# Transformer trunk: gated FFNs, attention with pooling, and gated matrix-memory mixer

A Trainium2 kernel in raw Bass, and a series of changes to it. Each change is traced through the code, then its result is given.

The kernel runs a trunk of feed-forward blocks with an attention-and-pooling mixer and a four-head gated mixer between them, each engine following its own instruction stream. In `odd_mixer`, `core_items` numbers the matmul products that rotate through `PS[5]`, `PS[6]` and `PS[7]`; product `r` uses bank `5 + r % 3`, its reader waits for `item_done` to reach `r + 1`, and its reader's increment of `item_read[r % 3]` lets product `r + 3` take the bank. The numerator of a head accumulates in `PS[0]` to `PS[3]` and its denominator in `PS[4]`, and the scalar, vector and pool engines turn them into `YH` and `YL`. Several buffers share bytes: `VH` and `YH` lie over `XM`, `YL` lies over `XC`, and `BD0` lies over `TMP[:, 5:8, :]`. Every order between engines comes from a counted semaphore wait.

## The inputs

The reference program's inputs, by name, type and shape:

~~~text
x: float32 [1, 512, 1024]
rel_bias: float32 [32, 8]
norm_gains: float32 [2, 3, 1024]
ffn_w_gate: float32 [2, 2, 1024, 2816]
ffn_w_up: float32 [2, 2, 1024, 2816]
ffn_w_down: float32 [2, 2, 2816, 1024]
ev_w_in: float32 [1, 1024, 2048]
ev_q_gain: float32 [1, 64]
ev_k_gain: float32 [1, 64]
ev_pool_w: float32 [1, 4, 128, 128]
ev_pool_scale: float32 [1, 512]
ev_w_out: float32 [1, 1024, 1024]
od_w_in: float32 [1, 1024, 4096]
od_conv_w: float32 [1, 4, 2048]
od_conv_b: float32 [1, 2048]
od_wq: float32 [1, 512, 4, 4]
od_wk: float32 [1, 512, 4, 4]
od_wv: float32 [1, 512, 4, 4]
od_w_gates: float32 [1, 6144, 8]
od_b_gates: float32 [1, 8]
od_skip: float32 [1, 2048]
od_out_gain: float32 [1, 2048]
od_w_out: float32 [1, 2048, 1024]
~~~

## The kernel

This version passes the check below. Parts that the changes do not touch are left out, as marked.

~~~python
import math
from contextlib import ExitStack
import numpy as np
import concourse.bass as bass
from concourse import mybir
F32 = mybir.dt.float32
F32R = mybir.dt.float32r
ACT = mybir.ActivationFunctionType
ALU = mybir.AluOpType
P = 128
T = 512
DM = 1024
KX = DM // P
NFFN = 4
FF = 2816
FT = FF // P
SLOTS = 4
KMAX = 8
EPS = 1e-6
HA, EA = 8, 64
NG = 4
WINDOWS = (2, 4, 8, 16)
PAD = 16
PATTERNS = ((128, 1), (512, 4), (2048, 16))
BUCKETS, MAX_DISTANCE = 32, 2048
BW = T + P
NEG = -2.0 ** 100
HC = 4
INNER = 2 * DM
CT = INNER // P
HT_ = CT // HC
EC = INNER // HC
TAPS = 4
TT = T // P
FFN_QUADS = 17
Q_FFN = (0, 23, 40, 69)
Q_EIN, Q_EOUT = 17, 21
Q_OIN, Q_OOUT = 57, 65
Q_END = 86
GATE_UNIT = 8
C_NORM, C_CONV, C_CONVB, C_SKIP, C_GAIN, C_PSC, C_QG, C_KG, C_BG = 0, 48, 112, 128, 144, 160, 164, 165, 166
NPAR = 167
K_ID, K_ONE, K_HS, K_MASK, K_FIX, K_SEL, K_ROW = 0, 128, 256, 384, 416, 480, 516
NCST = 521
def t5_bucket(d):
    exact = BUCKETS // 2
    f = np.maximum(d.astype(np.float32), np.float32(1))
    large = exact + (np.log(f / exact) / np.float32(math.log(MAX_DISTANCE / exact)) * (BUCKETS - exact)).astype(np.int32)
    return np.where(d < exact, d, np.minimum(large, BUCKETS - 1))
# ... lines 50 to 78 left out
    pick = np.zeros((P, 8 * P), np.float32)
    pick[0:16] = np.concatenate([c[:, K_HS + 16 * m:K_HS + 16 * m + 16].T for m in range(8)], 1)
    return c, hot, pick
def core_items():
    items = []
    for h in range(HC):
        if h == 0:
            items.append((0, "A", 0))
        items += [(h, "q", c) for c in range(HT_)]
        items.append((h, "v", 0))
        if h:
            items.append((h - 1, "ms", 0))
        items += [(h, "v", c) for c in range(1, HT_)] + [(h, "M", 0), (h, "EM", 0)]
        items += [(h, "s", j) for j in range(TT)]
        if h + 1 < HC:
            items.append((h + 1, "A", 0))
    items.append((HC - 1, "ms", 0))
    return {item: r for r, item in enumerate(items)}
def trunk(nc, xT, par_d, cst_d, hot_d, relb_d, w3_d, wgr_d, poolw_d, pick_d, gu_d, down_d, down2_d, ein_d, eout_d, oin_d,
          oout_d, skew_d, out_d):
    ctx = ExitStack()
    with ctx:
        def sb(name, shape, dt=F32):
            return ctx.enter_context(nc.sbuf_tensor(name, shape, dt))
        def sem(name):
            return ctx.enter_context(nc.semaphore(name))
        X = sb("X", [P, KX, T])
        RSTD = sb("RSTD", [P, T])
        SQ = sb("SQ", [P, T])
        PAR = sb("PAR", [P, NPAR])
        CST = sb("CST", [P, NCST])
        W3 = sb("W3", [P, 5, CT, 4])
        WP = sb("WP", [P, 2 * CT, 2 * HC])
        EPST = sb("EPST", [P, 1])
        QG = sb("QG", [P, 1])
        ATT = sb("ATT", [P, 3, 4 * HA])
        ACOL = sb("ACOL", [P, TT, HC])
        WPS = sb("WPS", [P, 2 * CT, 4 * HC], F32R)
        SELR = sb("SELR", [P, HC + 1], F32R)
        RBH = sb("RBH", [P, HA], F32R)
        RBL = sb("RBL", [P, HA], F32R)
        def region(name, nbytes):
            base = nc.sbuf_base
            sb(name, [P, nbytes // 4])
            return base
        TB = T * 4
# ... lines 125 to 129 left out
        def at(name, shape, base, offset, dt=F32):
            return nc.alloc_sbuf_tensor_at(name, shape, dt, offset=base + offset)
        SB = KMAX * P * 4
        RAW = [at(f"RAW{s}", [P, KMAX * P], ring0, 2 * s * SB) for s in range(SLOTS)]
        LO = [at(f"LO{s}", [P, KMAX * P], ring0, 2 * s * SB, F32R) for s in range(SLOTS)]
        HI = [at(f"HI{s}", [P, KMAX * P], ring0, (2 * s + 1) * SB, F32R) for s in range(SLOTS)]
        TMP = at("TMP", [P, 8, T], tmp0, 0)
        XH = at("XH", [P, KX, T], xr0, 0, F32R)
        XL = at("XL", [P, KX, T], xr0, 8 * TB, F32R)
        HH = at("HH", [P, 8, T], hr0, 0, F32R)
        HL = at("HL", [P, 8, T], hr0, 8 * TB, F32R)
        STG = at("STG", [P, HA, BW], e0, 0)
        RELB = at("RELB", [P, HA], e0, 20480)
        HOT = at("HOT", [P, BW], e0, 20544)
        HOTR = at("HOTR", [P, BW], e0, 20544, F32R)
        QK = at("QK", [P, 8, T], e0, 0)
        SQB = at("SQB", [P, 8, T], e0, 8 * TB)
        V = SQB
        G = at("G", [P, HA, T], e0, 16 * TB)
        U = at("U", [P, NG, PAD + T], e0, 24 * TB)
        WSUM = at("WSUM", [P, 2, PAD + T], e0, 24 * TB + NG * (PAD + T) * 4)
        POOLW = at("POOLW", [P, NG, P], e0, 31 * TB)
        QZ = [at(f"QZ{half}", [P, 4, T], hr0, 8 * TB * half) for half in range(2)]
        ROWH = at("ROWH", [P, T], tmp0, 5 * TB, F32R)
        ROWL = at("ROWL", [P, T], tmp0, 6 * TB, F32R)
        PICK = at("PICK", [P, 8 * P], e0, 32 * TB)
        PICKR = at("PICKR", [P, 8 * P], e0, 32 * TB, F32R)
        WGR = at("WGR", [P, 3, CT, 4, 2 * HC], e0, 29 * TB)
        XM = at("XM", [P, CT, T], e0, 0)
        XC = at("XC", [P, CT, T], e0, CT * TB)
        MEM = at("MEM", [P, 2, T], e0, 2 * CT * TB, F32R)
        GXH = at("GXH", [P, 2, T], tmp0, 2 * TB, F32R)
        GXL = at("GXL", [P, 2, T], tmp0, 4 * TB, F32R)
        BD0 = at("BD0", [P, 3, HT_, P], tmp0, 5 * TB)
        YH = at("YH", [P, CT, T], e0, 0, F32R)
        YL = at("YL", [P, CT, T], e0, CT * TB, F32R)
        SZ = at("SZ", [P, CT, T], hr0, 0)
        Q = at("Q", [P, HT_, T], xr0, 0)
        AM = at("AM", [P, HT_, P], xr0, 4 * TB)
        AM0 = at("AM0", [P, HT_, P], tmp0, 2 * TB)
        PO = [0] + [sum(T - P * i for i in range(j)) for j in range(1, TT + 1)]
        PTL = at("PTL", [P, PO[TT]], xr0, 5 * TB, F32R)
        PTH = at("PTH", [P, PO[TT]], xr0, 8 * TB, F32R)
        VH = at("VH", [P, CT, T], e0, 0, F32R)
        VL = at("VL", [P, HT_, T], ring0, 6 * SB, F32R)
        BD = at("BD", [P, 3, HT_, P], xr0, 12 * TB)
        SQX = at("SQX", [P, T], xr0, 15 * TB)
        GT, SG, SR, HT = (TMP[:, 2 * i:2 * i + 2, :] for i in range(4))
        ident = CST[:, K_ID:K_ID + P]
        ones = CST[:, K_ONE:K_ONE + P]
        def par(col):
            return PAR[:, col:col + 1]
        PS = [ctx.enter_context(nc.psum_tensor(f"PS{b}", [P, T], F32)) for b in range(8)]
        AUX = PS[4]
# ... lines 184 to 218 left out
        ITEM = core_items()
        OUT_BANKS = (4, 6, 7, 5)
        ROWS = [(hp, i, half) for hp in range(HA // 2) for i in range(TT) for half in range(2)]
        POOL_AT = {8 + 5 * g: g for g in range(NG)}
        def read_out(eng, item):
            r = ITEM[item]
            eng.wait_ge(item_read[r % 3], r // 3 + 1)
        def read_through(eng, item):
            for r in range(ITEM[item] - 2, ITEM[item] + 1):
                eng.wait_ge(item_read[r % 3], r // 3 + 1)
        def walk_ffn(eng, step):
            with eng.Fori(0, 2) as third:
                for lq in range(6):
                    step(third, lq, False)
            for lq in range(5):
                step(2, lq, True)
        def is_gate_up(lq, last):
            return lq < (3 if last else 4)
# ... lines 237 to 239 left out
            def load(q, j, src):
                sp.wait_ge(unit_done, 4 * q + j - 3)
                sp.dma_start(RAW[j][:, 0:src.shape[1]], src).then_inc(weights_in[j], 16)
# ... lines 243 to 262 left out
            def projection(q0, n, src, after):
                with sp.Fori(1, n) as i:
                    for j in range(SLOTS):
                        load(q0 + i, j, src[i * 4 + j])
                for j in range(SLOTS):
                    if q0 == Q_OIN and j == 3:
                        sp.wait_ge(num_done, HC)
                    load(q0 + n, j, after[j])
# ... lines 271 to 302 left out
        def _(pe):
            def unit(q, j, kt, hi, lo, order=None, ready=None, bank=None):
                bank = j if bank is None else bank
                pe.wait_ge(lo_ready, 4 * q + j + 1)
                pe.wait_ge(bank_free, 4 * q + j + 1)
                products(j, bank, order or list(range(kt)), 0, kt, hi, lo, ready)
# ... lines 309 to 319 left out
            def xh(k):
                return XH[:, k, :]
            def xl(k):
                return XL[:, k, :]
            def x_tile_ready(r):
                return lambda k: pe.wait_ge(xl_ready, 8 * r + k + 1)
            def two_units(q, ready):
                for n0, n1 in ((0, KX - 1), (KX - 1, KX)):
                    for j in range(2):
                        pe.wait_ge(lo_ready, 4 * q + j + 1)
                        pe.wait_ge(bank_free, 4 * q + j + 1)
                        products(j, j, list(range(KX)), n0, n1, xh, xl, ready if j == 0 else None)
            def norm(r):
                if r == 0:
                    pe.wait_ge(cst_in, 16)
                pe.wait_ge(sq_ready, 8 * r + 8)
                pe.matmul(AUX[:], ones, SQ[:], start=True, stop=True).then_inc(norm_sum, 1)
# ... lines 337 to 371 left out
            def even_mixer():
# ... lines 373 to 407 left out
                def scores(a):
# ... lines 409 to 416 left out
                    pe.matmul(PS[a % 2][:, 0:n], QZ[half][:, hp, i * P:i * P + P], QK[:, 4 + hp, 0:n],
                              start=True, stop=True).then_inc(s_done, 1)
                def turn(a):
                    _, i, _ = ROWS[a]
# ... lines 421 to 442 left out
                def pool_group(g):
                    pe.wait_ge(diff_ready, g + 1)
                    if g == 0:
                        pe.wait_ge(qk_normed, 8)
                    if g >= 2:
                        pe.wait_ge(pool_lo, g - 1)
                    pe.matmul(PS[4 + g % 2][:], POOLW[:, g, :], U[:, g, PAD:], start=True,
                              stop=True).then_inc(pool_mm, 1)
                for a in range(len(ROWS) + 3):
                    if a < len(ROWS):
# ... lines 453 to 459 left out
                def mixed_ready(k):
                    pe.wait_ge(pool_lo if k >= 4 else attn_lo, k % 4 + 1)
# ... lines 462 to 465 left out
            def odd_mixer():
# ... lines 467 to 469 left out
                for j in range(1, SLOTS):
                    unit(q0, j, KX, xh, xl)
                def bank(item):
                    r = ITEM[item]
                    if r >= 3:
                        pe.wait_ge(item_read[r % 3], r // 3)
                    return PS[5 + r % 3]
                def joined(h):
                    pe.wait_ge(bd_ready, h + 1)
                    ps = bank((h, "A", 0))
                    for c in range(HT_):
                        last = pe.matmul(ps[:, c * P:c * P + P], (BD if h else BD0)[:, 0, c, :],
                                         (BD if h else BD0)[:, 1, c, :], start=True, stop=True)
                    last.then_inc(item_done, 1)
                for u in range(4, 2 * CT):
                    unit(q0 + u // 4, u % 4, KX, xh, xl)
# ... lines 486 to 493 left out
                    if z == 8:
                        pe.wait_ge(gate_rows, 1)
                        pe.matmul(PS[5][0:32 + HC, :], CST[:, K_SEL:K_SEL + 32 + HC], TMP[:, 2, :], start=True,
                                  stop=True).then_inc(fg_rows, 1)
                    if z == 13:
                        pe.wait_ge(a_rows, 1)
# ... lines 500 to 506 left out
                def mean_square(h):
                    ps = bank((h, "ms", 0))
                    pe.wait_ge(ssq_step, 3 * h + 3)
                    pe.matmul(ps[:], ones, SQ[:], start=True, stop=True).then_inc(item_done, 1)
                pe.wait_ge(acol_ready, 1)
                for h in range(HC):
                    read_through(pe, (h, "A", 0))
                    for c in range(HT_):
                        ps = bank((h, "q", c))
                        pe.matmul(ps[:], (AM if h else AM0)[:, c, :], XC[:, HT_ * h + c, :], start=True, stop=True).then_inc(item_done, 1)
                    for c in range(HT_):
                        ps = bank((h, "v", c))
                        for j in range(TT):
                            last = pe.matmul(ps[:, j * P:j * P + P], XM[:, HT_ * h + c, j * P:j * P + P],
                                             (BD if h else BD0)[:, 2, c, :], start=True, stop=True)
                        last.then_inc(item_done, 1)
                        if h and c == 0:
                            mean_square(h - 1)
                    if h == 0:
                        pe.wait_ge(mem_lo, 1)
                        pe.wait_ge(sel_ready, 1)
                    pick = SELR[:, h:h + 1].to_broadcast([P, P])
                    for n, name in enumerate(("M", "EM")):
                        ps = bank((h, name, 0))
                        pe.matmul(ps[:], pick, MEM[:, n, :], start=True, stop=True).then_inc(item_done, 1)
                    read_through(pe, (h, "q", HT_ - 1))
                    for j in range(TT):
                        ps = bank((h, "s", j))
                        for c in range(HT_):
                            last = pe.matmul(ps[:, 0:T - P * j], XC[:, HT_ * h + c, j * P:j * P + P], Q[:, c, j * P:],
                                             start=(c == 0), stop=(c == HT_ - 1))
                        last.then_inc(item_done, 1)
                    if h:
                        pe.wait_ge(num_read, HT_ * h)
                    else:
                        pe.wait_ge(bank_free, 4 * Q_OOUT + 4)
                    one = SELR[:, HC:HC + 1].to_broadcast([P, P])
                    for j in range(TT):
                        pe.wait_ge(ptl_ready, TT * h + j + 1)
                        pth, ptl = PTH[:, PO[j]:PO[j + 1]], PTL[:, PO[j]:PO[j + 1]]
                        keys, end = slice(j * P, j * P + P), j == TT - 1
                        for c in range(HT_):
                            vh = VH[:, HT_ * h + c, keys]
                            pe.matmul(PS[c][:, j * P:], vh, pth, start=(j == 0), stop=False)
                            pe.matmul(PS[c][:, j * P:], vh, ptl, start=False, stop=False)
                            pe.matmul(PS[c][:, j * P:], VL[:, c, keys], pth, start=False, stop=end)
                        pe.matmul(PS[4][:, j * P:], one, pth, start=(j == 0), stop=False)
                        last = pe.matmul(PS[4][:, j * P:], one, ptl, start=False, stop=end)
                        if j == 1 and h + 1 < HC:
                            joined(h + 1)
                    last.then_inc(num_done, 1)
                def y_tile_ready(half):
                    return lambda k: pe.wait_ge(yl_ready, 8 * half + k + 1)
                for half in range(2):
                    for q in range(2):
                        first = half == 0 and q == 0
                        for j in range(SLOTS):
                            if first and j == 0:
                                pe.wait_ge(den_abs, HC)
                            if first and j == 3:
                                read_out(pe, (HC - 1, "ms", 0))
                            if half == 0 and q == 1 and j == 0:
                                pe.wait_ge(num_read, CT)
                            unit(Q_OOUT + 2 * half + q, j, KX, lambda k: YH[:, 8 * half + k, :],
                                 lambda k: YL[:, 8 * half + k, :], bank=OUT_BANKS[j] if first else None,
# ... lines 572 to 581 left out
        def _(act):
            steps = [0]
            def link(ins):
                steps[0] += 1
                ins.then_inc(scalar_step, 1)
                act.wait_ge(scalar_step, steps[0])
            def split_hi(q, j, kt):
                act.wait_ge(weights_in[j], 16 * (q + 1))
                act.activation(HI[j][:, 0:kt * P], RAW[j][:, 0:kt * P], ACT.Copy).then_inc(hi_ready, 1)
            def gain_tile(r, m):
                act.activation(XH[:, m, :], X[:, m, :], ACT.Copy, scale=par(C_NORM + 8 * r + m)).then_inc(xh_ready, 1)
            def square_tile(r, m):
                if 8 * r + m >= 2:
                    act.wait_ge(sq_ready, 8 * r + m - 1)
                act.activation(GT[:, m % 2, :], X[:, m, :], ACT.Square).then_inc(sqt_ready, 1)
            def norm(r):
                act.wait_ge(norm_sum, r + 1)
                act.activation(RSTD[:], AUX[:], ACT.Sqrt, scale=1.0 / DM, bias=EPST[:]).then_inc(std_ready, 1)
            def residual_tile(q, j, r, m):
                if r is not None:
                    act.wait_ge(bank_free, 4 * q + j + 5)
                    gain_tile(r, m)
                    square_tile(r, m)
# ... lines 605 to 631 left out
            def even_mixer():
# ... lines 633 to 655 left out
                def exponentials(a):
                    _, i, _ = ROWS[a]
                    n = (i + 1) * P
                    act.wait_ge(s_shift, a + 1)
                    if a >= 3:
                        act.wait_ge(pt_done, a - 2)
                    act.activation(TMP[:, 2 + a % 3, 0:n], TMP[:, a % 2, 0:n], ACT.Exp, scale=-1.0,
                                   bias=ATT[:, 0, a:a + 1], accum_out=ATT[:, 1, a:a + 1]).then_inc(p_exp, 1)
                def turned(a):
                    _, i, _ = ROWS[a]
                    n = (i + 1) * P
                    act.wait_ge(pt_done, a + 1)
                    if a >= 3:
                        act.wait_ge(pv_done, a - 2)
                    act.activation(TMP[:, 5 + a % 3, 0:n], PS[2 + a % 2][:, 0:n], ACT.Copy).then_inc(pt_ready, 1)
                for a in range(len(ROWS) + 5):
# ... lines 672 to 677 left out
                    if a - 2 in POOL_AT:
                        g = POOL_AT[a - 2]
                        act.wait_ge(pool_mm, g + 1)
                        act.activation(HH[:, 4 + g, :], PS[4 + g % 2][:], ACT.Copy,
                                       scale=par(C_PSC + g)).then_inc(pool_hi, 1)
                    if a >= 12 and (a - 12) % 8 == 0:
                        hp = (a - 12) // 8
# ... lines 685 to 690 left out
            def odd_mixer():
                def silu_conv(c):
                    act.wait_ge(conv_step, 3 * c + 3)
                    act.activation(XC[:, c, :], XC[:, c, :], ACT.Silu).then_inc(xc_ready, 1)
                def gates():
                    act.wait_ge(gate_sum, 2 * CT)
                    act.wait_ge(mem_clear, 1)
                    act.activation(TMP[0:4 * HC, 2, :], AUX[0:4 * HC, :], ACT.Identity,
                                   bias=PAR[0:4 * HC, C_BG:C_BG + 1]).then_inc(gate_rows, 1)
                def log_sigmoid():
                    act.wait_ge(fg_rows, 1)
                    act.activation(TMP[0:HC, 3, :], PS[5][32:32 + HC, :], ACT.Abs).then_inc(fg_abs, 1)
                    act.wait_ge(fg_abs, 1)
                    link(act.activation(TMP[0:HC, 3, :], TMP[0:HC, 3, :], ACT.Exp, scale=-1.0))
                    act.activation(TMP[0:HC, 3, :], TMP[0:HC, 3, :], ACT.Ln, bias=ones[0:HC, 0:1]).then_inc(log_rows, 1)
                def read(h, name, c, out, **kw):
                    r = ITEM[(h, name, c)]
                    act.wait_ge(item_done, r + 1)
                    ins = act.activation(out, PS[5 + r % 3][:], ACT.Copy, **kw)
                    ins.then_inc(item_read[r % 3], 1)
                    return r
                act.wait_ge(cst_in, 16)
                act.activation(SELR[:], CST[:, K_ROW:K_ROW + HC + 1], ACT.Copy).then_inc(sel_ready, 1)
                for lq in range(8):
                    for j in range(SLOTS):
# ... lines 716 to 724 left out
                        if c < CT:
                            if c == 13:
                                act.wait_ge(prep_ready, 2)
                            act.activation(XC[:, c, :], XM[:, c, :], ACT.Identity, scale=par(C_CONV + 3 * CT + c),
                                           bias=par(C_CONVB + c)).then_inc(tap0, 1)
                        else:
                            act.activation(SZ[:, c - CT, :], GT[:, c % 2, :], ACT.Silu).then_inc(sz_ready, 1)
# ... lines 732 to 741 left out
                            log_sigmoid()
                        if c == CT + 14:
                            act.wait_ge(mem_lo, 1)
                            read(0, "A", 0, AM0[:], scale=EC ** -0.5)
                        if c == CT + 12:
                            act.wait_ge(m_rows, 1)
                            link(act.activation(TMP[0:HC, 3, :], TMP[0:HC, 3, :], ACT.Exp, scale=-1.0))
                            for n in range(2):
                                act.activation(MEM[0:HC, n, :], TMP[0:HC, 2 + n, :], ACT.Copy).then_inc(mem_hi, 1)
                def finish_y(h):
                    for c in range(HT_):
                        act.wait_ge(y_ready, HT_ * h + c + 1)
                        act.activation(YH[:, HT_ * h + c, :], TMP[:, 2 + c, :], ACT.Copy).then_inc(yh_ready, 1)
                def root(h):
                    read_out(act, (h, "ms", 0))
                    act.activation(RSTD[:], RSTD[:], ACT.Sqrt).then_inc(tstd_ready, 1)
                def square_numerator(h, c):
                    if c == 3:
                        act.wait_ge(ssq_step, 3 * h + 1)
                    act.activation((SQ[:], SQX[:], TMP[:, 6, :], SQX[:])[c], PS[c][:], ACT.Square).then_inc(num_sq, 1)
                for h in range(HC):
                    for c in range(HT_):
                        if h:
                            square_numerator(h - 1, c)
                        read(h, "q", c, Q[:, c, :])
                    if h >= 2:
                        finish_y(h - 2)
                    for c in range(HT_):
                        r = ITEM[(h, "v", c)]
                        act.wait_ge(item_done, r + 1)
                        act.activation(VH[:, HT_ * h + c, :], PS[5 + r % 3][:], ACT.Copy).then_inc(vh_ready, 1)
                    if h:
                        root(h - 1)
                    read(h, "M", 0, TMP[:, 6, :])
                    read_out(act, (h, "M", 0))
                    for j in range(TT + 2):
                        if j >= 2:
                            read_out(act, (h, "s", j - 2))
                            act.activation(PTH[:, PO[j - 2]:PO[j - 1]], TMP[:, j % 2, 0:T - P * (j - 2)],
                                           ACT.Copy).then_inc(pth_ready, 1)
                        if j == TT or j == TT + 1:
                            continue
                        n = TT * h + j
                        if n >= 2:
                            act.wait_ge(ptl_ready, n - 1)
                        act.activation(TMP[:, j % 2, 0:T - P * j], TMP[:, 6, j * P:], ACT.Exp, scale=-1.0,
                                       bias=ACOL[:, j, h:h + 1]).then_inc(wt_exp, 1)
                    if h + 1 < HC:
                        read(h + 1, "A", 0, AM[:], scale=EC ** -0.5)
                    act.wait_ge(num_done, h + 1)
                    act.activation(RSTD[:], PS[4][:], ACT.Abs).then_inc(den_abs, 1)
                for c in range(HT_):
                    square_numerator(HC - 1, c)
                finish_y(HC - 2)
                root(HC - 1)
                split_hi(Q_OOUT, 3, 8)
                finish_y(HC - 1)
                for lq in range(4):
                    for j in range(SLOTS):
                        residual_tile(Q_OOUT + lq, j, 5 if lq >= 2 else None, 4 * (lq % 2) + j)
                        split_hi(Q_OOUT + lq + 1, j, 8)
            act.wait_ge(small_ready, 1)
            act.activation(ATT[:, 0, 0:1], EPST[:], ACT.Copy)
            act.wait_ge(par_in, 16)
            split_hi(0, 0, 8)
            for m in range(KX):
# ... lines 808 to 830 left out
        def _(dve):
            steps = [0]
            def link(ins):
                steps[0] += 1
                ins.then_inc(vector_step, 1)
                dve.wait_ge(vector_step, steps[0])
            def split_lo(q, j, kt):
                dve.wait_ge(hi_ready, 4 * q + j + 1)
                dve.tensor_tensor(LO[j][:, 0:kt * P], RAW[j][:, 0:kt * P], HI[j][:, 0:kt * P].bitcast(F32),
                                  ALU.subtract).then_inc(lo_ready, 1)
            def new_x_tile(r, m):
                dve.wait_ge(xh_ready, 8 * r + m + 1)
                dve.scalar_tensor_tensor(XL[:, m, :], X[:, m, :], par(C_NORM + 8 * r + m), XH[:, m, :].bitcast(F32),
                                         ALU.mult, ALU.subtract).then_inc(xl_ready, 1)
            def norm(r):
                dve.wait_ge(std_ready, r + 1)
                dve.reciprocal(RSTD[:], RSTD[:]).then_inc(rstd_ready, 1)
                dve.wait_ge(rstd_ready, r + 1)
            def scaled(q, j, out):
                dve.wait_ge(unit_done, 4 * q + j + 1)
                dve.tensor_tensor(out, PS[j][:], RSTD[:], ALU.mult).then_inc(bank_free, 1)
            def residual_tile(q, j, r, m, factor, bank=None):
                dve.wait_ge(unit_done, 4 * q + j + 1)
                dve.scalar_tensor_tensor(X[:, m, :], PS[j if bank is None else bank][:], factor, X[:, m, :], ALU.mult,
                                         ALU.add).then_inc(bank_free, 1)
                if r is not None:
                    new_x_tile(r, m)
            def ffn(f, q0, r, after):
                def step(third, lq, last):
                    q = q0 + 6 * third + lq
                    for j in range(SLOTS):
                        if is_gate_up(lq, last):
# ... lines 863 to 865 left out
                            else:
                                dve.wait_ge(sr_ready, 22 * f + 8 * third + (m + 1))
                                dve.wait_ge(unit_done, 4 * q + j + 1)
                                dve.tensor_tensor(HT[:, m % 2, :], PS[j][:], SR[:, m % 2, :],
                                                  ALU.mult).then_inc(bank_free, 1)
                        else:
                            residual_tile(q, j, r if last else None, 4 * (lq - (3 if last else 4)) + j, 0.5)
# ... lines 873 to 880 left out
            def even_mixer():
                def norm_q(n):
                    dve.wait_ge(qk_bcast, n + 1)
                    for half in range(2):
                        h = slice(EA * half, EA * half + EA)
                        last = dve.scalar_tensor_tensor(QZ[half][h, n - 4, :], QK[h, n - 4, :], QG[h, :], PS[n][h, :],
                                                        ALU.mult, ALU.mult)
                    last.then_inc(qk_normed, 1)
                for lq in range(4):
                    for j in range(SLOTS):
# ... lines 891 to 902 left out
                        if u == 13:
                            for n in range(4):
                                dve.wait_ge(qk_bcast, n + 1)
                                dve.scalar_tensor_tensor(QK[:, 4 + n, :], QK[:, 4 + n, :], par(C_KG),
                                                         PS[4 + n][:], ALU.mult, ALU.mult).then_inc(qk_normed, 1)
                            dve.wait_ge(qz_clear, 2)
                        if u == 14:
# ... lines 910 to 923 left out
                def normed(a):
# ... lines 925 to 929 left out
                    dve.tensor_scalar(TMP[:, 2 + a % 3, 0:n], TMP[:, 2 + a % 3, 0:n], ATT[:, 2, a:a + 1], None,
                                      ALU.mult).then_inc(p_ready, 1)
                dve.wait_ge(skew_in, 16 * HA)
                for a in range(len(ROWS) + 6):
# ... lines 934 to 956 left out
            def odd_mixer():
                def conv(c):
                    dve.wait_ge(tap0, c + 1)
                    for n, back in enumerate((1, 2, 3)):
                        if n:
                            dve.wait_ge(conv_step, 3 * c + n)
                        dve.scalar_tensor_tensor(XC[:, c, back:], XM[:, c, 0:T - back],
                                                 par(C_CONV + (TAPS - 1 - back) * CT + c), XC[:, c, back:],
                                                 ALU.mult, ALU.add).then_inc(conv_step, 1)
                def gate_rows_m():
                    fg, la = TMP[0:HC, 3, :], TMP[0:HC, 4, :]
# ... lines 968 to 977 left out
                for lq in range(8):
                    for j in range(SLOTS):
# ... lines 980 to 989 left out
                        if c == CT + 13:
                            for n in range(2):
                                dve.wait_ge(mem_hi, n + 1)
                                last = dve.tensor_tensor(MEM[32:32 + HC, n, :], TMP[0:HC, 2 + n, :],
                                                         MEM[0:HC, n, :].bitcast(F32), ALU.subtract)
                            last.then_inc(mem_lo, 1)
                            dve.wait_ge(a_turned, 1)
                            dve.tensor_copy(ACOL[:].rearrange("p j h -> p (j h)"),
                                            PS[6][:, 0:TT * HC]).then_inc(acol_ready, 1)
                def item(h, name, c):
                    r = ITEM[(h, name, c)]
                    dve.wait_ge(item_done, r + 1)
                    return PS[5 + r % 3], item_read[r % 3]
                def squares(h):
                    for n, other in enumerate((SQX[:], TMP[:, 6, :], SQX[:])):
                        dve.wait_ge(num_sq, 4 * h + n + 2)
                        if n:
                            dve.wait_ge(ssq_step, 3 * h + n)
                        dve.tensor_tensor(SQ[:], SQ[:], other, ALU.add).then_inc(ssq_step, 1)
                    dve.wait_ge(den_abs, h + 1)
                    link(dve.tensor_tensor(RSTD[:], RSTD[:], TMP[:, 7, :], ALU.max))
                    link(dve.scalar_tensor_tensor(RSTD[:], RSTD[:], EPS, RSTD[:], ALU.mult, ALU.mult))
                def head_factor(h):
                    ps, read = item(h, "ms", 0)
                    dve.scalar_tensor_tensor(RSTD[:], ps[:], 1.0 / EC, RSTD[:], ALU.mult, ALU.add).then_inc(read, 1)
                def scale_numerator(h):
                    dve.wait_ge(tstd_ready, h + 1)
                    link(dve.reciprocal(RSTD[:], RSTD[:]))
                    for c in range(HT_):
                        if h:
                            dve.wait_ge(yl_ready, HT_ * (h - 1) + c + 1)
                        dve.scalar_tensor_tensor(TMP[:, 2 + c, :], PS[c][:], par(C_GAIN + HT_ * h + c), RSTD[:],
                                                 ALU.mult, ALU.mult).then_inc(num_read, 1)
                def add_skip(h):
                    for c in range(HT_):
                        ch = HT_ * h + c
                        dve.wait_ge(num_read, ch + 1)
                        dve.scalar_tensor_tensor(TMP[:, 2 + c, :], XC[:, ch, :], par(C_SKIP + ch), TMP[:, 2 + c, :],
                                                 ALU.mult, ALU.add).then_inc(y_pre, 1)
                for h in range(HC):
                    if h:
                        squares(h - 1)
                    for c in range(HT_):
                        ps, read = item(h, "v", c)
                        dve.wait_ge(vh_ready, HT_ * h + c + 1)
                        dve.tensor_tensor(VL[:, c, :], ps[:], VH[:, HT_ * h + c, :].bitcast(F32),
                                          ALU.subtract).then_inc(read, 1)
                        if h and c == 0:
                            head_factor(h - 1)
                    ps, read = item(h, "EM", 0)
                    dve.tensor_copy(TMP[:, 7, :], ps[:]).then_inc(read, 1)
                    if h:
                        scale_numerator(h - 1)
                    def weighted_lo(j):
                        dve.wait_ge(pth_ready, TT * h + j + 1)
                        dve.tensor_tensor(PTL[:, PO[j]:PO[j + 1]], TMP[:, j % 2, 0:T - P * j],
                                          PTH[:, PO[j]:PO[j + 1]].bitcast(F32), ALU.subtract).then_inc(ptl_ready, 1)
                    for j in range(TT):
                        dve.wait_ge(wt_ready, TT * h + j + 1)
                        ps, read = item(h, "s", j)
                        weights = TMP[:, j % 2, 0:T - P * j]
                        dve.tensor_tensor(weights, ps[:, 0:T - P * j], weights, ALU.mult).then_inc(read, 1)
                        if j:
                            weighted_lo(j - 1)
# ... lines 1054 to 1061 left out
                for lq in range(4):
                    for j in range(SLOTS):
                        residual_tile(Q_OOUT + lq, j, 5 if lq >= 2 else None, 4 * (lq % 2) + j, 1.0,
                                      OUT_BANKS[j] if lq == 0 else None)
                        split_lo(Q_OOUT + lq + 1, j, 8)
            dve.memset(EPST[:], EPS).then_inc(small_ready, 1)
            dve.wait_ge(par_in, 16)
            dve.tensor_scalar(QG[:], par(C_QG), EA ** -0.5, None, ALU.mult).then_inc(bank_free, SLOTS)
            split_lo(0, 0, 8)
            for m in range(KX):
# ... lines 1072 to 1097 left out
        def _(pool):
            steps = [0]
            def link(ins):
                steps[0] += 1
                ins.then_inc(pool_step, 1)
                pool.wait_ge(pool_step, steps[0])
            def square_tile(r, m):
                pool.wait_ge(sqt_ready, 8 * r + m + 1)
                if m:
                    pool.wait_ge(sq_ready, 8 * r + m)
                    pool.tensor_tensor(SQ[:], SQ[:], GT[:, m % 2, :], ALU.add).then_inc(sq_ready, 1)
                else:
                    pool.tensor_copy(SQ[:], GT[:, 0, :]).then_inc(sq_ready, 1)
            def ffn(f, q0, r):
                def step(third, lq, last):
                    if is_gate_up(lq, last):
                        for m in (2 * lq, 2 * lq + 1):
                            pair = 22 * f + 8 * third + (m + 1)
                            pool.wait_ge(silu_ready, pair)
                            pool.tensor_tensor(SR[:, m % 2, :], SG[:, m % 2, :], RSTD[:], ALU.mult).then_inc(sr_ready, 1)
                            pool.wait_ge(hh_ready, pair)
                            pool.tensor_tensor(HL[:, m, :], HT[:, m % 2, :], HH[:, m, :].bitcast(F32),
# ... lines 1120 to 1148 left out
                    link(pool.tensor_tensor(out, WGR[:, t, :, 0, :], WGR[:, t, :, 1, :], ALU.add))
                    link(pool.tensor_tensor(out, out, WGR[:, t, :, 2, :], ALU.add))
                    pool.tensor_tensor(out, out, WGR[:, t, :, 3, :], ALU.add).then_inc(prep_ready, 1)
            def block_diagonals(h):
                if h:
                    pool.wait_ge(item_done, ITEM[(h - 1, "v", HT_ - 1)] + 1)
                mask = CST[:, K_MASK:K_MASK + 32].unsqueeze(1).unsqueeze(3).to_broadcast([P, HT_, 32, 4])
                for t in range(3):
                    w = W3[:, (3, 4, 2)[t], HT_ * h:HT_ * h + HT_, :].unsqueeze(2).to_broadcast([P, HT_, 32, 4])
                    last = pool.tensor_tensor((BD if h else BD0)[:, t].rearrange("p c (g o) -> p c g o", g=32), w, mask, ALU.mult)
                last.then_inc(bd_ready, 1)
            def outputs(h):
                for c in range(HT_):
                    n = HT_ * h + c
                    pool.wait_ge(y_pre, n + 1)
                    pool.wait_ge(sz_ready, n + 1)
                    pool.tensor_tensor(TMP[:, 2 + c, :], TMP[:, 2 + c, :], SZ[:, n, :], ALU.mult).then_inc(y_ready, 1)
                for c in range(HT_):
                    n = HT_ * h + c
                    pool.wait_ge(yh_ready, n + 1)
                    pool.tensor_tensor(YL[:, n, :], TMP[:, 2 + c, :], YH[:, n, :].bitcast(F32),
                                       ALU.subtract).then_inc(yl_ready, 1)
# ... lines 1171 to 1209 left out
            ffn(3, Q_FFN[3], None)
def tiles(w):
    i, o = w.shape
    return w.reshape(i // P, P, o // P, P).transpose(2, 1, 0, 3).reshape(o // P, P, (i // P) * P)
def lay_out(a):
    w = {}
    w["xT"] = a["x"][0].T.reshape(KX, P, T).transpose(1, 0, 2)
    gate, up, down = (a[n].reshape((NFFN,) + a[n].shape[2:]) for n in ("ffn_w_gate", "ffn_w_up", "ffn_w_down"))
    w["gu"] = np.stack([np.stack([tiles(gate[f]), tiles(up[f])], 1).reshape(2 * FT, P, KMAX * P) for f in range(NFFN)])
    w["down"] = np.stack([np.concatenate([tiles(down[f][t * 1024:t * 1024 + 1024]) for t in range(2)])
                          for f in range(NFFN)])
    w["down2"] = np.stack([tiles(down[f][2048:]) for f in range(NFFN)])
    w["ein"] = tiles(a["ev_w_in"][0])
    w["eout"] = tiles(a["ev_w_out"][0])
    w["oin"] = tiles(a["od_w_in"][0])
    w["oout"] = np.concatenate([tiles(a["od_w_out"][0][t * 1024:t * 1024 + 1024]) for t in range(2)])
    column = lambda v: v.reshape(-1, P).T
    bias = np.zeros((P, 1), np.float32)
    bias[0:2 * HC, 0] = a["od_b_gates"][0]
    w["par"] = np.concatenate([
        a["norm_gains"].reshape(6, KX, P).transpose(2, 0, 1).reshape(P, 48),
        a["od_conv_w"][0].reshape(TAPS, CT, P).transpose(2, 0, 1).reshape(P, TAPS * CT),
        column(a["od_conv_b"][0]), column(a["od_skip"][0]), column(a["od_out_gain"][0]), column(a["ev_pool_scale"][0]),
        np.tile(a["ev_q_gain"][0], 2)[:, None], np.tile(a["ev_k_gain"][0], 2)[:, None], bias], 1)
    w["cst"], w["hot"], w["pick"] = shape_constants()
    w["relb"] = np.concatenate([a["rel_bias"], np.ones((2, HA), np.float32),
                                np.zeros((P - BUCKETS - 2, HA), np.float32)])
    blocks = [a[n][0] for n in ("od_wq", "od_wk", "od_wv")] + [a[n][0].transpose(0, 2, 1) for n in ("od_wq", "od_wk")]
    w["w3"] = np.stack([b.reshape(CT, P, 4).transpose(1, 0, 2) for b in blocks], 1)
    gates = a["od_w_gates"][0].reshape(3, CT, P // 4, 1, 4, 2 * HC)
    w["wgr"] = np.broadcast_to(gates, (3, CT, P // 4, 4, 4, 2 * HC)).transpose(2, 3, 0, 1, 4, 5).reshape(P, -1)
    w["poolw"] = a["ev_pool_w"][0].transpose(1, 0, 2)
    return {n: np.ascontiguousarray(v) for n, v in w.items()}
def kernel(**inputs):
    import concourse.bacc as bacc
    from concourse.bass_utils import run_bass_kernel_spmd
    w = lay_out({n: np.asarray(v) for n, v in inputs.items()})
    nc = bacc.Bacc("TRN2", target_bir_lowering=False, num_devices=1)
    names = ["xT", "par", "cst", "hot", "relb", "w3", "wgr", "poolw", "pick", "gu", "down", "down2", "ein", "eout", "oin", "oout"]
    arrays = {n + "_dram": w[n] for n in names}
    args = [nc.dram_tensor(n + "_dram", w[n].shape, F32, kind="ExternalInput").ap() for n in names]
    args.append(nc.dram_tensor("skew_dram", (HA, P, BW), F32, kind="Internal").ap())
    args.append(nc.dram_tensor("out_dram", (P, KX, T), F32, kind="ExternalOutput").ap())
    trunk(nc, *args)
    r = run_bass_kernel_spmd(nc, [arrays], core_ids=[0])
    out = r.results[0]["out_dram"]
    return out.transpose(1, 0, 2).reshape(DM, T).T.reshape(1, T, DM)
~~~

## The check

Each version is built for the chip and then run in the instruction-level simulator with its race detector on. The run must end, and the outputs must be finite and agree with the reference within bounds. A version can fail by a data race (a PSUM bank conflict among them), a semaphore race, a deadlock, NaN or inf, wrong values, a read of memory that it has not written, or a refusal by the build. The simulator fills memory that was never written with NaN and refuses most reads of bytes that still belong to an earlier tile.

## Change 1, to the kernel above

~~~diff
--- before.py
+++ after.py
@@ -85,10 +85,10 @@
         if h == 0:
             items.append((0, "A", 0))
         items += [(h, "q", c) for c in range(HT_)]
-        items.append((h, "v", 0))
+        items += [(h, "v", 0), (h, "v", 1)]
         if h:
             items.append((h - 1, "ms", 0))
-        items += [(h, "v", c) for c in range(1, HT_)] + [(h, "M", 0), (h, "EM", 0)]
+        items += [(h, "v", 2), (h, "M", 0), (h, "EM", 0), (h, "v", 3)]
         items += [(h, "s", j) for j in range(TT)]
         if h + 1 < HC:
             items.append((h + 1, "A", 0))
@@ -520,15 +520,15 @@
                             last = pe.matmul(ps[:, j * P:j * P + P], XM[:, HT_ * h + c, j * P:j * P + P],
                                              (BD if h else BD0)[:, 2, c, :], start=True, stop=True)
                         last.then_inc(item_done, 1)
-                        if h and c == 0:
+                        if h and c == 1:
                             mean_square(h - 1)
-                    if h == 0:
-                        pe.wait_ge(mem_lo, 1)
-                        pe.wait_ge(sel_ready, 1)
-                    pick = SELR[:, h:h + 1].to_broadcast([P, P])
-                    for n, name in enumerate(("M", "EM")):
-                        ps = bank((h, name, 0))
-                        pe.matmul(ps[:], pick, MEM[:, n, :], start=True, stop=True).then_inc(item_done, 1)
+                        if h == 0 and c == 2:
+                            pe.wait_ge(mem_lo, 1)
+                            pe.wait_ge(sel_ready, 1)
+                        pick = SELR[:, h:h + 1].to_broadcast([P, P])
+                        for n, name in enumerate(("M", "EM")) if c == 2 else ():
+                            ps = bank((h, name, 0))
+                            pe.matmul(ps[:], pick, MEM[:, n, :], start=True, stop=True).then_inc(item_done, 1)
                     read_through(pe, (h, "q", HT_ - 1))
                     for j in range(TT):
                         ps = bank((h, "s", j))
@@ -748,8 +748,8 @@
                             link(act.activation(TMP[0:HC, 3, :], TMP[0:HC, 3, :], ACT.Exp, scale=-1.0))
                             for n in range(2):
                                 act.activation(MEM[0:HC, n, :], TMP[0:HC, 2 + n, :], ACT.Copy).then_inc(mem_hi, 1)
-                def finish_y(h):
-                    for c in range(HT_):
+                def finish_y(h, tiles):
+                    for c in tiles:
                         act.wait_ge(y_ready, HT_ * h + c + 1)
                         act.activation(YH[:, HT_ * h + c, :], TMP[:, 2 + c, :], ACT.Copy).then_inc(yh_ready, 1)
                 def root(h):
@@ -765,14 +765,15 @@
                             square_numerator(h - 1, c)
                         read(h, "q", c, Q[:, c, :])
                     if h >= 2:
-                        finish_y(h - 2)
+                        finish_y(h - 2, (2, 3))
                     for c in range(HT_):
                         r = ITEM[(h, "v", c)]
                         act.wait_ge(item_done, r + 1)
                         act.activation(VH[:, HT_ * h + c, :], PS[5 + r % 3][:], ACT.Copy).then_inc(vh_ready, 1)
+                        if c == 2:
+                            read(h, "M", 0, TMP[:, 6, :])
                     if h:
                         root(h - 1)
-                    read(h, "M", 0, TMP[:, 6, :])
                     read_out(act, (h, "M", 0))
                     for j in range(TT + 2):
                         if j >= 2:
@@ -788,14 +789,16 @@
                                        bias=ACOL[:, j, h:h + 1]).then_inc(wt_exp, 1)
                     if h + 1 < HC:
                         read(h + 1, "A", 0, AM[:], scale=EC ** -0.5)
+                    if h:
+                        finish_y(h - 1, (0, 1))
                     act.wait_ge(num_done, h + 1)
                     act.activation(RSTD[:], PS[4][:], ACT.Abs).then_inc(den_abs, 1)
                 for c in range(HT_):
                     square_numerator(HC - 1, c)
-                finish_y(HC - 2)
+                finish_y(HC - 2, (2, 3))
                 root(HC - 1)
                 split_hi(Q_OOUT, 3, 8)
-                finish_y(HC - 1)
+                finish_y(HC - 1, range(HT_))
                 for lq in range(4):
                     for j in range(SLOTS):
                         residual_tile(Q_OOUT + lq, j, 5 if lq >= 2 else None, 4 * (lq % 2) + j)
@@ -1034,10 +1037,13 @@
                         dve.wait_ge(vh_ready, HT_ * h + c + 1)
                         dve.tensor_tensor(VL[:, c, :], ps[:], VH[:, HT_ * h + c, :].bitcast(F32),
                                           ALU.subtract).then_inc(read, 1)
-                        if h and c == 0:
+                        if h and c == 1:
                             head_factor(h - 1)
-                    ps, read = item(h, "EM", 0)
-                    dve.tensor_copy(TMP[:, 7, :], ps[:]).then_inc(read, 1)
+                        if c == 2:
+                            ps, read = item(h, "EM", 0)
+                            if h == 0:
+                                item(0, "v", 3)
+                            dve.tensor_copy(TMP[:, 7, :], ps[:]).then_inc(read, 1)
                     if h:
                         scale_numerator(h - 1)
                     def weighted_lo(j):
~~~

The change moves `M` and `EM` ahead of the last `v` item and `ms` behind the second, on each engine that issues or reads them, and splits `finish_y` into tile pairs. Two things are to be checked: whether at head 0 every matmul reading `BD0` has finished before `EM` is copied into `TMP[:, 7, :]`, and whether `finish_y(h - 1, (0, 1))` gets its `y_ready` without needing anything the scalar engine does later.

`BD0` starts at `tmp0, 5 * TB` and holds 3·4·128·4 = 6144 bytes, three `TB`, so `BD0[:, 2]` occupies `TMP[:, 7, :]`. At head 0 its readers are the `v` products, now items 5, 6, 7 and 10, with `M` at 8 and `EM` at 9. The tensor engine issues them in that order and increments on each product's last matmul. Before the copy, `item(h, "EM", 0)` waits for 10 and `item(0, "v", 3)` for 11, so all sixteen matmuls reading `BD0[:, 2]` are finished.

`finish_y(h - 1, (0, 1))` waits for `y_ready` up to 4(h-1)+2. `outputs(h - 1)` raises all four counts before its first `yh_ready` wait, needing `sz_ready` and `y_pre`; `y_pre` follows `num_read` from `scale_numerator(h - 1)`. That needs `root(h - 1)`, and from h = 2 `yl_ready` of head h-2. Its `YH` tiles 0 and 1 were issued an iteration earlier, tiles 2 and 3 earlier in this one, and `root` also stands ahead.

Reading `M` before `root` is safe for `TMP[:, 6, :]`: the `ms` matmul, already counted, waited for all three `ssq_step` increments.

Verdict: it passes the check.

Result: the version passed the check.

## Change 2, to the kernel above

~~~diff
--- before.py
+++ after.py
@@ -85,17 +85,17 @@
         if h == 0:
             items.append((0, "A", 0))
         items += [(h, "q", c) for c in range(HT_)]
-        items.append((h, "v", 0))
+        items += [(h, "v", 0), (h, "v", 1)]
         if h:
             items.append((h - 1, "ms", 0))
-        items += [(h, "v", c) for c in range(1, HT_)] + [(h, "M", 0), (h, "EM", 0)]
+        items += [(h, "v", 2), (h, "M", 0), (h, "EM", 0), (h, "v", 3)]
         items += [(h, "s", j) for j in range(TT)]
         if h + 1 < HC:
             items.append((h + 1, "A", 0))
     items.append((HC - 1, "ms", 0))
     return {item: r for r, item in enumerate(items)}
-def trunk(nc, xT, par_d, cst_d, hot_d, relb_d, w3_d, wgr_d, poolw_d, pick_d, gu_d, down_d, down2_d, ein_d, eout_d, oin_d,
-          oout_d, skew_d, out_d):
+def trunk(nc, xT, par_d, cst_d, hot_d, relb_d, w3_d, wgr_d, poolw_d, pick_d, gu_d, down_d, down2_d, ein_d, eout_d,
+          oin_d, oout_d, skew_d, out_d):
     ctx = ExitStack()
     with ctx:
         def sb(name, shape, dt=F32):
~~~

The change reorders the `v`, `ms`, `M` and `EM` entries in `core_items`, leaves the engines' code as it was, and rewraps the signature of `trunk`. Two things are to be checked: whether the `item_done` count awaited for `(h, "v", 1)` at `h >= 1` implies that this item's own matmuls have completed, and whether each `bank` wait on `item_read` still covers the previous reader of that bank.

At h = 1 the new list numbers `v` 0 as 20, `v` 1 as 21 and `ms` as 22. The tensor engine still runs `mean_square(h - 1)` under `if h and c == 0:`, so its increments come as `v` 0 to 21, `ms` to 22, `v` 1 to 23. The scalar engine's `VH` loop awaits `r + 1` = 22 for `v` 1 and then reads `PS[5 + 21 % 3]`, which is `PS[5]`. The `ms` matmul, in `PS[6]`, supplies that 22 while the four `v` 1 matmuls into `PS[5]` are still to complete.

The bank waits still match the numbers. `v` 1 waits for `item_read[0]` at 7, the reader of item 18, and `ms` for `item_read[1]` at 7, the reader of item 19. Head 0 is clean too: `v` 3 is item 10, and both readers wait for 11 before they go on to `M` and `EM`.

So at head 1 the scalar engine reads `PS[5]` with the tensor engine writing the same bank, unordered; the Trainium skill's "PSUM — Partial Sum Buffer" says hardware does not arbitrate this.

Verdict: it fails with a data race.

Result: the version failed with a data race.

~~~text
PsumBankConflict: PSUM bank conflict (core 0): Activation READ(PS5) and the earlier PE WRITE(PS5) both use PSUM bank 5, partitions 0-31, and nothing orders them: the earlier instruction is PE instruction #6552 and engine Activation is only synchronized with PE instructions through #6549. Two engines may not access one 2048-byte PSUM bank within the same 32-partition quadrant at the same time, reads included and whether or not their bytes overlap (here partitions 0-127 on PE and 0-127 on Activation): the bank is one single-ported RAM per partition and the hardware does not arbitrate. On trn2 the NEFF runs to completion and NRT reports TRAINIUM_NC_ERROR_TYPE_PSUM_COLLISION (NRT_EXEC_COMPLETED_WITH_ERR, code 1004), a colliding read can return corrupted data and a colliding Activation or DVE write is mostly dropped; measured for every pairing of a PE write, an Activation read or write and a DVE read or write in one block, clean across quadrants and across banks. Order the two with a semaphore wait, or put them on different banks. (neuron-cc's scheduler fences such pairs, in a pass concourse does not run; Tile serializes the accesses to each PSUM bank.)
[cut]
~~~

## Change 3, on top of change 1

~~~diff
--- before.py
+++ after.py
@@ -1041,8 +1041,6 @@
                             head_factor(h - 1)
                         if c == 2:
                             ps, read = item(h, "EM", 0)
-                            if h == 0:
-                                item(0, "v", 3)
                             dve.tensor_copy(TMP[:, 7, :], ps[:]).then_inc(read, 1)
                     if h:
                         scale_numerator(h - 1)
~~~

The change removes the vector engine's head-0 call `item(0, "v", 3)`, which waited on `item_done` before the copy of `EM` into `TMP[:, 7, :]`. Two things are to be checked: whether the matmuls of `(0, "v", 3)` have finished reading `BD0[:, 2, 3, :]` before that copy writes, and whether the remaining wait for `(h, "EM", 0)` covers the matmul whose bank the copy reads.

`BD0` begins at `tmp0, 5 * TB`, and its third block, `BD0[:, 2]`, begins 2·4·128·4 = 4096 bytes later, at 7·`TB`; those bytes are `TMP[:, 7, :]`. `BD0[:, 2, 3, :]` is columns 384 to 511 of that row. In `core_items` head 0 has `EM` as item 9 and `(0, "v", 3)` as item 10, and the tensor engine issues `EM` before that product. The vector engine now waits only for `item_done` at 10, and the copy writes all 512 columns.

Count 10 says that items 0 to 9 have finished. The four matmuls of `(0, "v", 3)` make it 11 and are still reading or unissued. Their own bank wait, `item_read[1]` at 3, is met by the vector read of `v` 2, which precedes the copy, so neither side orders the other. `vh_ready` for tile 3 is awaited only in the next pass of the vector loop.

The remaining wait does cover `PS[5]`, since `EM` is the tenth increment. Its copy nevertheless overwrites weights that `(0, "v", 3)` has yet to read.

Verdict: it fails with a data race.

Result: the version failed with a data race.

~~~text
RaceCondition: Single-core race (core 0)
READ(BD0_88) without proper synchronization with prior op WRITE(TMP_61) which is DVE instruction #790, but this READ is only synchronized with DVE instructions through #789.
Prior Instruction I-15276 : DVE TensorCopy wait:S[item_done]>=10 out=[dt.float32@TMP_61_set+3584:[[4096, 128], [1, 512]]] in=[dt.float32@PS5_set:[[512, 128], [1, 512]]]  update:S[item_read0]++1
Current Instruction I-9006 :  PE Matmult wait:S[item_read1]>=3 out=[dt.float32@PS6_set:[[512, 128], [1, 128]]] in=[dt.float32@BD0_88_set+1408:[[1536, 128], [1, 128]], dt.float32@XM_83_set+1536:[[8192, 128], [1, 128]]] start_tensor_calc=True stop_tensor_calc=True tile_size=(128, 128) tile_position=(0, 0) 
~~~

## Change 4, on top of change 1

~~~diff
--- before.py
+++ after.py
@@ -536,9 +536,7 @@
                             last = pe.matmul(ps[:, 0:T - P * j], XC[:, HT_ * h + c, j * P:j * P + P], Q[:, c, j * P:],
                                              start=(c == 0), stop=(c == HT_ - 1))
                         last.then_inc(item_done, 1)
-                    if h:
-                        pe.wait_ge(num_read, HT_ * h)
-                    else:
+                    if h == 0:
                         pe.wait_ge(bank_free, 4 * Q_OOUT + 4)
                     one = SELR[:, HC:HC + 1].to_broadcast([P, P])
                     for j in range(TT):
@@ -546,6 +544,8 @@
                         pth, ptl = PTH[:, PO[j]:PO[j + 1]], PTL[:, PO[j]:PO[j + 1]]
                         keys, end = slice(j * P, j * P + P), j == TT - 1
                         for c in range(HT_):
+                            if h and j == 0:
+                                pe.wait_ge(num_read, HT_ * (h - 1) + c + 1)
                             vh = VH[:, HT_ * h + c, keys]
                             pe.matmul(PS[c][:, j * P:], vh, pth, start=(j == 0), stop=False)
                             pe.matmul(PS[c][:, j * P:], vh, ptl, start=False, stop=False)
~~~

The change replaces the tensor engine's single `num_read` wait for all four numerator banks with one wait per bank, before that bank's first matmul of heads after the first. Two things are to be checked: whether both `square_numerator` and `scale_numerator` have finished with `PS[c]` when its `start=True` matmul issues, and whether the `ACT.Abs` read of `PS[4]` has finished before `PS[4]` is restarted.

`PS[c]` of head h-1 has two readers. `square_numerator(h - 1, c)` on the scalar engine increments `num_sq`, and `squares(h - 1)` waits for `num_sq` up to 4(h-1)+4 on the vector engine. `scale_numerator(h - 1)` comes later on that same queue, reads `PS[c]` in order of `c`, and increments `num_read` each time. The count `HT_ * (h - 1) + c + 1` is therefore reached when the vector read of `PS[c]` has finished, and all four squares finished before it. The wait stands in front of the `start=True` matmul of the same `c`.

`PS[4]` is restarted after the `c` loop of j = 0, so after `num_read` has reached 4h. `squares(h - 1)` waits for `den_abs` at h before `scale_numerator(h - 1)`, and `den_abs` is the increment of the `ACT.Abs` read of `PS[4]`. That read has finished.

The next `ACT.Abs` overwrites `RSTD` only after `num_done` at h+1. The tensor engine reaches it past the c = 3 wait, so every vector use of the old `RSTD` is complete. Each new wait asks for no more than the replaced one, which adds no circular dependency.

Verdict: it passes the check.

Result: the version passed the check.

## Change 5, to the kernel above

~~~diff
--- before.py
+++ after.py
@@ -520,15 +520,15 @@
                             last = pe.matmul(ps[:, j * P:j * P + P], XM[:, HT_ * h + c, j * P:j * P + P],
                                              (BD if h else BD0)[:, 2, c, :], start=True, stop=True)
                         last.then_inc(item_done, 1)
-                        if h and c == 0:
+                        if h and c == 1:
                             mean_square(h - 1)
-                    if h == 0:
-                        pe.wait_ge(mem_lo, 1)
-                        pe.wait_ge(sel_ready, 1)
-                    pick = SELR[:, h:h + 1].to_broadcast([P, P])
-                    for n, name in enumerate(("M", "EM")):
-                        ps = bank((h, name, 0))
-                        pe.matmul(ps[:], pick, MEM[:, n, :], start=True, stop=True).then_inc(item_done, 1)
+                        if h == 0 and c == 2:
+                            pe.wait_ge(mem_lo, 1)
+                            pe.wait_ge(sel_ready, 1)
+                        pick = SELR[:, h:h + 1].to_broadcast([P, P])
+                        for n, name in enumerate(("M", "EM")) if c == 2 else ():
+                            ps = bank((h, name, 0))
+                            pe.matmul(ps[:], pick, MEM[:, n, :], start=True, stop=True).then_inc(item_done, 1)
                     read_through(pe, (h, "q", HT_ - 1))
                     for j in range(TT):
                         ps = bank((h, "s", j))
@@ -536,9 +536,7 @@
                             last = pe.matmul(ps[:, 0:T - P * j], XC[:, HT_ * h + c, j * P:j * P + P], Q[:, c, j * P:],
                                              start=(c == 0), stop=(c == HT_ - 1))
                         last.then_inc(item_done, 1)
-                    if h:
-                        pe.wait_ge(num_read, HT_ * h)
-                    else:
+                    if h == 0:
                         pe.wait_ge(bank_free, 4 * Q_OOUT + 4)
                     one = SELR[:, HC:HC + 1].to_broadcast([P, P])
                     for j in range(TT):
@@ -546,6 +544,8 @@
                         pth, ptl = PTH[:, PO[j]:PO[j + 1]], PTL[:, PO[j]:PO[j + 1]]
                         keys, end = slice(j * P, j * P + P), j == TT - 1
                         for c in range(HT_):
+                            if h and j == 0:
+                                pe.wait_ge(num_read, HT_ * (h - 1) + c + 1)
                             vh = VH[:, HT_ * h + c, keys]
                             pe.matmul(PS[c][:, j * P:], vh, pth, start=(j == 0), stop=False)
                             pe.matmul(PS[c][:, j * P:], vh, ptl, start=False, stop=False)
~~~

The change reissues the tensor engine's `ms`, `M` and `EM` matmuls in a new order relative to the `v` items, leaving `core_items` alone, and waits on `num_read` per bank. Two things are to be checked: whether the `item_done` count awaited for `(h, "v", 3)` implies that its own matmuls have completed, and whether all readers of `PS[c]` have finished before its first matmul of the next head.

`core_items` still numbers head 0's `v` products 5, 6, 7 and 8, `M` 9 and `EM` 10. The tensor engine now issues `v` 0 to 2, then `M`, `EM` and `v` 3, so `item_done` goes to 8, then 9 with `M`, 10 with `EM` and 11 with `v` 3. The scalar engine awaits 8 + 1 = 9 for `(0, "v", 3)` and copies `PS[7]` into `VH[:, 3, :]`. `VH` and `XM` are both placed at `e0, 0`, so the copy writes `XM[:, 3, :]`, the operand of the `v` 3 matmuls.

Completion of `M` alone releases that copy. `v` 3 waits only for `item_read[2]` at 2, met by the readers of items 2 and 5, so its reads of `XM` are unordered against the write.

`num_read` at 4(h-1)+c+1 is the vector read of `PS[c]`, behind a `num_sq` wait for all four squares, so the numerator banks hold. At head 1 `ms`, item 21, also trails `v` 1 and `head_factor` is released early, but head 0 runs first and its input is overwritten there.

Verdict: it fails with a data race.

Result: the version failed with a data race.

~~~text
RaceCondition: Single-core race (core 0)
READ(XM_83) without proper synchronization with prior op WRITE(VH_97) which is Activation instruction #684, but this READ is only synchronized with Activation instructions through #683.
Prior Instruction I-13146 : ACT Activation wait:S[item_done]>=9 out=[dt.float32r@VH_97_set+1536:[[8192, 128], [1, 512]]] in=[dt.float32@PS7_set:[[512, 128], [1, 512]], 0, 1, 0] func=ActivationFunctionType.Copy  update:S[vh_ready]++1
Current Instruction I-9006 :  PE Matmult wait:S[item_read2]>=2 out=[dt.float32@PS7_set:[[512, 128], [1, 128]]] in=[dt.float32@BD0_88_set+1408:[[1536, 128], [1, 128]], dt.float32@XM_83_set+1536:[[8192, 128], [1, 128]]] start_tensor_calc=True stop_tensor_calc=True tile_size=(128, 128) tile_position=(0, 0) 
~~~

## Change 6, on top of change 1

~~~diff
--- before.py
+++ after.py
@@ -520,15 +520,15 @@
                             last = pe.matmul(ps[:, j * P:j * P + P], XM[:, HT_ * h + c, j * P:j * P + P],
                                              (BD if h else BD0)[:, 2, c, :], start=True, stop=True)
                         last.then_inc(item_done, 1)
-                        if h and c == 1:
+                        if h and c == 0:
                             mean_square(h - 1)
-                        if h == 0 and c == 2:
-                            pe.wait_ge(mem_lo, 1)
-                            pe.wait_ge(sel_ready, 1)
-                        pick = SELR[:, h:h + 1].to_broadcast([P, P])
-                        for n, name in enumerate(("M", "EM")) if c == 2 else ():
-                            ps = bank((h, name, 0))
-                            pe.matmul(ps[:], pick, MEM[:, n, :], start=True, stop=True).then_inc(item_done, 1)
+                    if h == 0:
+                        pe.wait_ge(mem_lo, 1)
+                        pe.wait_ge(sel_ready, 1)
+                    pick = SELR[:, h:h + 1].to_broadcast([P, P])
+                    for n, name in enumerate(("M", "EM")):
+                        ps = bank((h, name, 0))
+                        pe.matmul(ps[:], pick, MEM[:, n, :], start=True, stop=True).then_inc(item_done, 1)
                     read_through(pe, (h, "q", HT_ - 1))
                     for j in range(TT):
                         ps = bank((h, "s", j))
~~~

The change moves the tensor engine's `ms` matmul back behind the first `v` item and `M` and `EM` behind the last, leaving `core_items` and the readers alone. Two things are to be checked: whether the `item_done` count that `read(h, "M", 0, ...)` awaits implies that the `M` matmul has completed, and whether the count awaited for `(h, "v", 1)` implies the same of its matmuls.

The list in the version it starts from numbers head 0 as `v` 0 to 2 at 5 to 7, `M` at 8, `EM` at 9 and `v` 3 at 10. The tensor engine now issues `v` 3 before `M` and `EM`, so `v` 3 raises `item_done` to 9, `M` to 10 and `EM` to 11. On the scalar engine `read(h, "M", 0, TMP[:, 6, :])` follows the `VH` copy of c = 2 and awaits 8 + 1 = 9, then reads `PS[5 + 8 % 3]`, which is `PS[7]`.

The ninth increment belongs to `v` 3, whose bank is `PS[6]`. The `M` matmul into `PS[7]` is issued behind it and waits for `item_read[2]` at 2, given by the readers of items 2 and 5, and for `mem_lo` and `sel_ready`, both raised before the head loop. The scalar read and the tensor write of one bank are unordered.

At head 1 `v` 1 is item 21 and `ms` 22, yet `mean_square` is issued after c = 0. `ms` supplies count 22, the one `v` 1's reader awaits: the same fault in `PS[5]`. Head 0 executes earlier, so `M`'s bank conflict is met first.

Verdict: it fails with a data race.

Result: the version failed with a data race.

~~~text
PsumBankConflict: PSUM bank conflict (core 0): Activation READ(PS7) and the earlier PE WRITE(PS7) both use PSUM bank 7, partitions 0-31, and nothing orders them: the earlier instruction is PE instruction #6463 and engine Activation is only synchronized with PE instructions through #6462. Two engines may not access one 2048-byte PSUM bank within the same 32-partition quadrant at the same time, reads included and whether or not their bytes overlap (here partitions 0-127 on PE and 0-127 on Activation): the bank is one single-ported RAM per partition and the hardware does not arbitrate. On trn2 the NEFF runs to completion and NRT reports TRAINIUM_NC_ERROR_TYPE_PSUM_COLLISION (NRT_EXEC_COMPLETED_WITH_ERR, code 1004), a colliding read can return corrupted data and a colliding Activation or DVE write is mostly dropped; measured for every pairing of a PE write, an Activation read or write and a DVE read or write in one block, clean across quadrants and across banks. Order the two with a semaphore wait, or put them on different banks. (neuron-cc's scheduler fences such pairs, in a pass concourse does not run; Tile serializes the accesses to each PSUM bank.)
[cut]
~~~

## Change 7, on top of change 1

~~~diff
--- before.py
+++ after.py
@@ -764,16 +764,16 @@
                         if h:
                             square_numerator(h - 1, c)
                         read(h, "q", c, Q[:, c, :])
-                    if h >= 2:
-                        finish_y(h - 2, (2, 3))
                     for c in range(HT_):
                         r = ITEM[(h, "v", c)]
                         act.wait_ge(item_done, r + 1)
                         act.activation(VH[:, HT_ * h + c, :], PS[5 + r % 3][:], ACT.Copy).then_inc(vh_ready, 1)
                         if c == 2:
                             read(h, "M", 0, TMP[:, 6, :])
-                    if h:
-                        root(h - 1)
+                            if h:
+                                root(h - 1)
+                    if h >= 2:
+                        finish_y(h - 2, (2, 3))
                     read_out(act, (h, "M", 0))
                     for j in range(TT + 2):
                         if j >= 2:
~~~

The change moves `root(h - 1)` up to just after the read of `M`, and `finish_y(h - 2, (2, 3))` down behind the loop that writes `VH`. Two things are to be checked: whether `head_factor(h - 1)` can release `ms` without the `VH` copy of `(h, "v", 3)`, and whether nothing that the `VH` loop or `root` waits on needs the `yh_ready` increments now issued later.

`root(h - 1)` waits through `read_out` for the reader of `ms`, the vector engine's `head_factor(h - 1)`, which now runs after c = 1 of the vector loop. Ahead of it on that queue stand `squares(h - 1)` and the `VL` writes of `v` 0 and `v` 1, needing `num_sq`, `den_abs` and the first two `vh_ready` of the head. The scalar engine has issued all of those, plus `v` 2 and `M`, before `root`. The `ms` matmul precedes `v` 2 on the tensor engine, so `(h, "v", 3)` is not needed. Until `scale_numerator(h - 1)` no vector instruction touches `RSTD` again.

`yh_ready` is awaited by `outputs(h - 2)`, whose `yl_ready` is awaited by `scale_numerator(h - 1)`, behind the vector engine's whole `v` loop. The `VH` loop waits on `item_done` of `v` products. Their banks, and those of `ms`, `M` and `EM` among them, are freed by the `q` reads, `VL` writes and `head_factor`, and their `BD` was already awaited by `joined(h)` in the preceding head.

`TMP[:, 4, :]` and `TMP[:, 5, :]` stay intact until `finish_y` reads them, because `scale_numerator(h - 1)` overwrites each only after its `yl_ready`. No circle forms.

Verdict: it passes the check.

Result: the version passed the check.
